# A change to a kernel

A Trainium2 kernel in raw Bass. Each change is traced through the code before it is run; then its result is given, and at the end why.

## The inputs

From the reference program:

~~~python
D_MODEL = 1024
BATCH = 1
SEQ = 256
DEPTH = 2
N_HEADS = 8
N_KV_HEADS = 2
HEAD_DIM = 64
ATTN_WIDTH = N_HEADS * HEAD_DIM
KV_WIDTH = N_KV_HEADS * HEAD_DIM
WINDOW = 128
BLOCK = 128
ROPE_DIM = HEAD_DIM // 4
ROPE_THETA = 500000.0
CONV_WIDTH = D_MODEL - ATTN_WIDTH
CONV_K = 3
MIX_WIDTH = ATTN_WIDTH + CONV_WIDTH
IN_WIDTH = ATTN_WIDTH + 2 * KV_WIDTH + 3 * CONV_WIDTH
SPLITS = (ATTN_WIDTH, ATTN_WIDTH + KV_WIDTH, ATTN_WIDTH + 2 * KV_WIDTH,
          ATTN_WIDTH + 2 * KV_WIDTH + CONV_WIDTH, ATTN_WIDTH + 2 * KV_WIDTH + 2 * CONV_WIDTH)
N_EXPERT_GROUPS = 4
EXPERTS_PER_GROUP = 8
N_EXPERTS = N_EXPERT_GROUPS * EXPERTS_PER_GROUP
TOP_K = 2
D_EXPERT = 512
MOE_BLOCK = 256
EPS = 1e-6
NEG_INF = -1e30
HEAD_DIM_2 = 128
ATTN_WIDTH_2 = N_HEADS * HEAD_DIM_2
IDX_HEADS = 16
IDX_DIM = 64
TOPK_MAX = 256
Q_BLOCK = 128
D_RNN = 1408
RNN_BLOCKS = 16
RNN_BLOCK_DIM = D_RNN // RNN_BLOCKS
CONV_WIDTH_2 = 4
LRU_C = 8.0
ROPE_THETA_2 = 10000.0
NORM_EPS = 1e-6
def setup_inputs(seed=0):
    out = dict(first_inputs(seed))
    for name, value in second_inputs(seed + 1).items():
        if name != "x":
            out[name + "_2"] = value
    return out
def setup_inputs(seed=0):
    import zlib
    import numpy as np
    out = dict(_drawn_inputs(seed))
    spreads = {}
    factors = {'attn_sink': 8.0,
     'norm_conv_out': 3.192,
     'b_router_group': 6.436,
     'b_router_expert': 4.127,
     'norm_g_2': 2.76,
     'conv_b_2': 3.291,
     'b_rg_2': 8.0,
     'b_ig_2': 8.0,
     'final_g_2': 2.78}
    for name, (base, spread) in spreads.items():
        noise = np.random.default_rng([zlib.crc32(name.encode()), seed]).standard_normal(out[name].shape)
        drawn = base * np.exp(spread * noise) if base else spread * noise
        out[name] = __import__('jax').numpy.asarray(drawn.astype(out[name].dtype))
    for name, factor in factors.items():
        out[name] = (out[name] * factor).astype(out[name].dtype)
    return out
~~~

## The kernel

This version passes the check below. Parts that the changes do not touch are left out, as marked.

~~~python
from contextlib import ExitStack
import numpy as np
import concourse.bass as bass
from concourse import mybir
F32 = mybir.dt.float32
F32R = mybir.dt.float32r
I32 = mybir.dt.int32
BF16 = mybir.dt.bfloat16
ALU = mybir.AluOpType
ACT = mybir.ActivationFunctionType
AX = mybir.AxisListType
P = 128
SEQ = 256
NT = SEQ // P
D = 1024
KD = D // P
DEPTH = 2
EPS = 1e-6
# ... lines 19 to 37 left out
ID = 64
TOPK = min(256, SEQ // 4)
RNN = 1408
RT = RNN // P
# ... lines 42 to 51 left out
BETWEEN = 2 * DEPTH
SECOND = BETWEEN + 1
FINAL = SECOND + DEPTH
FFN_STAGES = [2 * _layer + 1 for _layer in range(DEPTH)]
RING = 6
BESIDE = 1
RING2 = 4
CHUNKS = 4
EXTRA = 2
SLOT_F = 4096
# ... lines 62 to 67 stand in the diff
NBP = len(BLOCK_PAIRS)
COLS = {}
_at = 0
# ... lines 71 to 82 left out
def psum_tiles():
    names = []
    for layer in range(DEPTH):
# ... lines 86 to 101 left out
    for layer in range(DEPTH):
        names += [("hT", SECOND + layer, 0), ("hT", SECOND + layer, 1)]
        names += [("rope", layer, 0), ("hT", SECOND + layer, 2), ("hT", SECOND + layer, 3), ("rope", layer, 1)]
        for c in range(2, 14, 2):
            names += [("rope", layer, c), ("rope", layer, c + 1), ("ropeT", layer, c - 2), ("ropeT", layer, c - 1)]
# ... lines 107 to 114 stand in the diff
        for h in range(HEADS):
            names += [("S2", layer, h + 1)] if h + 1 < HEADS else []
            names += [("PT2", layer, h)]
            names += [("ga", layer, h + 1)] if h + 1 < HEADS else []
            names += [("Y2", layer, h)]
        names += [("mb", layer, j) for j in range(8)]
# ... lines 121 to 126 stand in the diff
    def __init__(self, eng, own, base=None):
        self.eng, self.own, self.base, self.n, self.last = eng, own, base or {}, {}, None
    def value(self, sem):
# ... lines 130 to 139 left out
    def settle(self):
        if self.last is not None:
            self.eng.wait_ge(*self.last)
def program(nc, x_in, cols_in, rows_in, rope1_in, gains_in, router_in, w_in, w_out, w_gate, w_up, w_down,
            positions, w_in2, w_lru, w_oa, w_or, w_o, out):
    with ExitStack() as ctx:
        def sem(name):
            return ctx.enter_context(nc.semaphore(name))
        ring = ctx.enter_context(nc.sbuf_tensor("ring", [P, RING2, SLOT_F], F32))
        x = ctx.enter_context(nc.sbuf_tensor("x", [P, NT, D], F32))
        with nc.sbuf_tensor("h", [P, NT, D], F32) as h:
            pass
        h_others = ctx.enter_context(nc.sbuf_tensor("h_others", [P, 2, NT, D], BF16))
        with nc.sbuf_tensor("hT", [P, KD, SEQ], F32) as hT:
            pass
        act_hi = ctx.enter_context(nc.sbuf_tensor("act_hi", [P, KD, SEQ], F32R))
# ... lines 156 to 158 left out
        before = ctx.enter_context(nc.sbuf_tensor("before", [P, P], F32))
# ... lines 160 to 172 left out
        stat = ctx.enter_context(nc.sbuf_tensor("stat", [P, 64], F32))
# ... lines 174 to 178 left out
        with nc.sbuf_tensor("work", [P, WORK], F32) as work:
# ... lines 180 to 245 left out
        ui = carve("b2", RT, SEQ)
# ... lines 247 to 268 left out
        def over_work(*parts, kind=F32R):
            got, over = [], 0
            with ExitStack() as once:
                for name, at, *shape in parts:
                    if at > over:
                        once.enter_context(nc.sbuf_tensor(f"below_{name}", [P, at - over], F32))
# ... lines 275 to 277 left out
        ui_hi_rest, merged_lo_t, ui_lo, gated = over_work(("ui_hi_rest", 6 * SEQ, RT - KD, SEQ),
# ... lines 279 to 285 left out
        ctx.enter_context(nc.sbuf_tensor("under_work", [P, WORK], F32))
        with nc.sbuf_tensor("ring_tail", [P, RING - RING2, SLOT_F], F32) as ring_tail:
            pass
        w_hi = ctx.enter_context(nc.sbuf_tensor("w_hi", [P, CHUNKS, 512], F32R))
        w_lo = ctx.enter_context(nc.sbuf_tensor("w_lo", [P, CHUNKS, 512], F32R))
        stream = ctx.enter_context(nc.sbuf_tensor("stream", [P, KD, 2, SEQ], F32R))
        hT_hi, hT_lo = stream[:, :, 0], stream[:, :, 1]
# ... lines 293 to 306 left out
        sumsq_ready = sem("sumsq_ready")
        mean_ready = sem("mean_ready")
# ... lines 309 to 342 left out
        chunk_hi = sem("chunk_hi")
# ... lines 344 to 347 left out
        rnn_gated = sem("rnn_gated")
        root_ready = sem("root_ready")
        hidden_ready = sem("hidden_ready")
        relu_ready = sem("relu_ready")
# ... lines 352 to 360 left out
        merged_lo = sem("merged_lo")
        ui_hi_ready = sem("ui_hi_ready")
        ui_lo_ready = sem("ui_lo_ready")
        gated_hi = sem("gated_hi")
        gated_lo = sem("gated_lo")
        def bank(name):
            return banks[TILE[name] % BANKS]
# ... lines 368 to 371 left out
        def full(eng, name):
            eng.wait_ge(psum_full[TILE[name] % BANKS], uses(name))
        def emptied(eng, name):
            eng.wait_ge(psum_read[TILE[name] % BANKS], uses(name))
        def col(layer, name, k, rows_=slice(0, P)):
# ... lines 377 to 387 left out
        GATE_TILES = [("gc", 0), ("gc", 1), ("u", 0), ("u", 1)] + [z for beside in BESIDE_HEAD[:6] for z in beside]
        PIECE_OF = {"gc": 2, "u": 3, "gb": 4}
        MIX_CHUNKS = ([(0, k, 1, 0, 512, ("q", 1) if k == KD - 1 else None) for k in range(KD)]
# ... lines 391 to 435 left out
        PROPE, PXR, PV, PLRU, PGR, PGA, PMB, PMA, PO = 0, 7, 10, 12, 14, 17, 19, 27, 35
# ... lines 437 to 444 left out
        def arrive2(eng, layer, j):
            at = layer * NB2 + j
            kind, _, n = B2_PIECES[j]
            eng.wait_ge(w_loaded["b2"][at % RING2], 16 * (at // RING2 + 1))
            if kind == "lru":
                return ring[:, at % RING2, 0:n].rearrange("p (b n) -> p b n", n=P)
            return piece(at % RING2, RT if kind == "or" else KD, n)
        def arrived_words(eng, layer, j):
            arrive2(eng, layer, j)
            return ring[:, (layer * NB2 + j) % RING2]
        SPLIT = ([(PROPE + c // 2, ("rope", c + 1), KD * 512) for c in range(2, 12, 2)]
                 + [(PXR, ("xr", 3), KD * 512), (PXR + 1, ("xr", 7), KD * 512), (PXR + 2, ("xr", 10), KD * 384)]
                 + [(PV, ("v", 1), KD * 512), (PV + 1, ("v", 3), KD * 512)]
                 + [(PGR, ("gr", 3), KD * 512), (PGR + 1, ("gr", 7), KD * 512), (PGR + 2, ("gr", 10), KD * 384)]
                 + [z for pc in range(4) for z in ((PMB + 2 * pc, None, KD * 256),
                                                   (PMB + 2 * pc + 1, ("mb", 2 * pc + 1), RT * 256))]
# ... lines 461 to 463 left out
        QXR, QV, QGR, QPAIR = 5, 8, 10, 13
        PAIRS = 8
        QO = QPAIR + 2 * PAIRS
        def chunks_of(q):
            return KD if SPLIT[q][2] == KD * 384 else -(-SPLIT[q][2] // 512)
        CHUNK0 = [sum(chunks_of(z) for z in range(q)) for q in range(len(SPLIT) + 1)]
        MARKED0 = [sum(chunks_of(z) - (SPLIT[z][1] is not None) for z in range(q)) for q in range(len(SPLIT) + 1)]
        def chunk(layer, q, c):
            return layer * CHUNK0[-1] + CHUNK0[q] + c
        def chunk_left(eng, g):
            layer, r = divmod(g, CHUNK0[-1])
            q = next(z for z in range(len(SPLIT)) if r < CHUNK0[z + 1])
            c, tile = r - CHUNK0[q], SPLIT[q][1]
            if tile is not None and c == chunks_of(q) - 1:
                full(eng, (tile[0], layer, tile[1]))
            else:
                eng.wait_ge(chunk_used, layer * MARKED0[-1] + MARKED0[q] + c + 1)
        def chunk_words(words, q, c):
            n = SPLIT[q][2]
            return words[:, c * 512:min(c * 512 + 512, n)]
# ... lines 484 to 486 left out
        PER_PAIR = 6
# ... lines 488 to 655 left out
        def _(act):
# ... lines 657 to 661 left out
            def square(stage, t):
                S(act.activation(h[:, t], x[:, t], ACT.Square, accum_out=stat[:, t:t + 1]), sumsq_ready)
            def copy_hT(stage, *tiles):
                for j in tiles:
                    full(act, ("hT", stage, j))
                    act.copy(hT_part(j), bank(("hT", stage, j))[:].rearrange("p (a b) -> p a b", b=P)
                             ).then_inc(psum_read[TILE[("hT", stage, j)] % BANKS], 1)
            def empty(name, dst, src, func=ACT.Copy, **kw):
                full(act, name)
                act.activation(dst, src, func, **kw).then_inc(psum_read[TILE[name] % BANKS], 1)
# ... lines 672 to 681 left out
            for layer in range(DEPTH):
                def round_chunks(cs):
                    for c in cs:
                        src = mix_weights(act, layer, c)
                        if layer * NMC + c >= CHUNKS:
                            mix_left(act, layer, c)
                        act.copy(mix_part(w_hi, layer, c), src).then_inc(mix_hi, 1)
                def round_hT(j):
                    full(act, ("hT", 2 * layer, j))
                    act.copy(hT_hi[:, 4 * (j % 2):4 * (j % 2) + 4, j // 2 * P:(j // 2 + 1) * P],
                             bank(("hT", 2 * layer, j))[:].rearrange("p (a b) -> p a b", b=P)).then_inc(x_hi1, 1)
# ... lines 693 to 722 left out
                def exponentials(hh):
                    act.wait_ge(negmax, layer * HEADS + hh + 1)
                    st = stat[:, 16 + 8 * (hh % 2):24 + 8 * (hh % 2)]
                    for qb in range(NT):
                        S(act.activation(s1[:, hh % 2, qb], s1[:, hh % 2, qb], ACT.Exp, bias=st[:, 2 + qb:3 + qb],
                                         accum_out=st[:, 4 + qb:5 + qb]))
# ... lines 729 to 738 left out
                for hh in range(HEADS):
# ... lines 740 to 743 left out
                    for nm, j in BESIDE_HEAD[hh]:
# ... lines 745 to 752 left out
                        else:
                            half = done_tiles - len(GATE_TILES)
# ... lines 755 to 775 left out
                act.activation(stat[:, 40:42], stat[:, 38:40], ACT.Exp).then_inc(route_exp_out, 1)
                load_gain(2 * layer + 2)
                if layer == DEPTH - 1:
                    full(act, ("rank", layer, 0))
                    act.dma_start(gain_second, gains_in[SECOND]).then_inc(gain_second_loaded, 16)
                M = moe[layer]
                def turn(i, first):
                    def m_full(m):
                        act.wait_ge(M[f"full{4 + m % 4}"], i * PER_BANK + (m // 4 + 1))
# ... lines 785 to 788 left out
                    for p in range(4):
# ... lines 790 to 792 left out
                        act.copy(gathered(0), m_bank(m)[:]).then_inc(M[f"read{4 + m % 4}"], 1)
                        if first and layer == 0 and p == 1:
                            second_block_tables()
                        if first and p == 0:
                            for t in range(NT):
                                act.copy(h_thirds[0][:, t], h[:, t]).then_inc(M["part1"], 1)
                            for t in range(NT):
                                act.wait_ge(M["rest1"], NT)
                                act.copy(h_thirds[1][:, t], h_rest[:, t]).then_inc(M["part2"], 1)
# ... lines 802 to 810 left out
                        act.copy(hidT, m_bank(m)[:]).then_inc(M[f"read{4 + m % 4}"], 1)
# ... lines 812 to 817 left out
                turn(0, True)
                act.wait_ge(trips_ready, layer + 1)
# ... lines 820 to 825 stand in the diff
            for layer in range(DEPTH):
                stage = SECOND + layer
# ... lines 828 to 836 stand in the diff
                    emptied(act, ("hT", stage, j))
                act.copy(hT_hi, hT[:]).then_inc(hT_hi_ready, 1)
                def round_weights(q, k0, k1):
                    w = arrive2(act, layer, SPLIT[q][0])
                    for k in range(k0, k1):
                        g = chunk(layer, q, k)
                        if g >= CHUNKS:
                            chunk_left(act, g - CHUNKS)
                        act.copy(w_hi[:, g % CHUNKS, 0:w.shape[2]], w[:, k]).then_inc(chunk_hi, 1)
                def empty_ropeT(c):
                    name = ("ropeT", layer, c)
                    if c < 12:
                        dst = (qT, kT, iqT)[c // 4]
                        pc, t = (c % 4) // 2, c % 2
# ... lines 851 to 855 left out
                def empty_v(j):
                    pc, t = j // 2, j % 2
# ... lines 858 to 867 left out
                round_weights(QXR, CHUNKS, KD)
                for q in (QXR, QXR + 1, QXR + 2):
                    round_weights(q + 1, 0, CHUNKS)
                    for j in range(4 * (q - QXR), min(4 * (q - QXR) + 4, RT)):
# ... lines 872 to 887 stand in the diff
                for j in range(RT):
                    emptied(act, ("xr", layer, j))
                for part, js in enumerate((range(0, 5), range(5, 8), range(8, RT))):
                    for j in js:
# ... lines 892 to 908 left out
                def silu_gates(j):
                    if j >= 8:
                        act.wait_ge(rnn_gated, RT * layer + j - 7)
# ... lines 912 to 929 stand in the diff
                for j in range(8, RT):
                    silu_gates(j)
                exponentials2(0)
                gate(0)
                for hh in range(HEADS):
                    empty(("PT2", layer, hh), pT2[:, hh % 2], bank(("PT2", layer, hh))[:, 0:3 * P])
# ... lines 936 to 963 stand in the diff
                            emptied(act, (nm, layer, j - 2) if j >= 2 else ("mb", layer, 6 + j))
                        S(act.activation(s2.rearrange("p a b -> p (a b)")[:, (j % 2) * SEQ:(j % 2 + 1) * SEQ],
                                         bank((nm, layer, j))[:, 0:SEQ], ACT.Sigmoid), sig_ready)
                    if pair == 0:
                        for half in range(2):
                            act.wait_ge(attn_gated, 2 * layer + half + 1)
                            act.copy(gated[:, 0, 4 * half:4 * half + 4], qT[:, 4 * half:4 * half + 4]).then_inc(gated_hi, 1)
                    if nm == "ma":
                        round_merged(j0)
                        round_merged(j0 + 1)
                    if pair + 1 < PAIRS:
# ... lines 975 to 984 stand in the diff
            def mean_square(stage, t):
                dve.wait_ge(sumsq_ready, NT * stage + t + 1)
                dve.tensor_scalar(stat[:, 2 + t:3 + t], stat[:, t:t + 1], 1.0 / D, EPS, ALU.mult, ALU.add
                                  ).then_inc(mean_ready, 1)
            def root_known(stage, t):
                dve.wait_ge(rstd_ready, NT * stage + t + 1 + min((stage + 1) // 2, DEPTH))
            def scale_rows(stage, t, dst=h, k0=0, k1=KD):
                if stage == SECOND:
                    dve.wait_ge(gain_second_loaded, 16)
                else:
                    dve.wait_ge(gain_loaded, 16 * (stage + (stage < SECOND)))
                by_row = "p (q k) -> p q k"
                into, of, by = dst[:, t], x[:, t], gain_second if stage == SECOND else gain[:]
                if stage in FFN_STAGES:
                    into = into.rearrange("p (k q) -> p q k", k=KD)[:, :, k0:k1]
                    of, by = of.rearrange(by_row, k=KD)[:, :, k0:k1], by.rearrange(by_row, k=KD)[:, :, k0:k1]
                S(dve.scalar_tensor_tensor(out=into, in0=of, scalar=stat[:, 4 + t:5 + t], in1=by,
                                           op0=ALU.mult, op1=ALU.mult), h_ready if k1 == KD else None)
            def normalise(stage, t, dst=h):
                mean_square(stage, t)
                root_known(stage, t)
                scale_rows(stage, t, dst)
            def last_hT(stage):
                name = ("hT", stage, 3)
                full(dve, name)
                dve.tensor_copy(hT_part(3), bank(name)[:].rearrange("p (a b) -> p a b", b=P)
                                ).then_inc(psum_read[TILE[name] % BANKS], 1)
# ... lines 1012 to 1062 left out
            def rest_of_chunks(layer, cs):
                for c in cs:
                    src = mix_weights(dve, layer, c)
# ... lines 1066 to 1068 left out
            def first_mixer(layer):
                stage = 2 * layer
                for j in range(4):
                    name, part = ("hT", stage, j), (slice(4 * (j % 2), 4 * (j % 2) + 4), slice(j // 2 * P, (j // 2 + 1) * P))
                    dve.wait_ge(x_hi1, 4 * layer + j + 1)
                    dve.tensor_tensor(hT_lo[:, part[0], part[1]], bank(name)[:].rearrange("p (a b) -> p a b", b=P),
                                      hT_hi[:, part[0], part[1]], ALU.subtract).then_inc(psum_read[TILE[name] % BANKS], 1)
# ... lines 1076 to 1301 left out
            def experts(layer):
# ... lines 1303 to 1325 left out
                def turn(i, cur, nxt, first):
# ... lines 1327 to 1332 left out
                    for p in range(4):
# ... lines 1334 to 1364 left out
                        for hf in range(2):
# ... lines 1366 to 1369 left out
                            dve.scalar_tensor_tensor(out=y_lo[:, cs], in0=m_bank(m)[:], scalar=slot_gate, in1=y_hi[:, cs],
                                                     op0=ALU.mult, op1=ALU.subtract).then_inc(M[f"read{4 + m % 4}"], 1)
# ... lines 1372 to 1385 left out
            def second(layer):
# ... lines 1387 to 1393 left out
                dve.tensor_tensor(hT_lo, hT[:], hT_hi, ALU.subtract).then_inc(hT_lo_ready, 1)
                for c in range(14):
# ... lines 1396 to 1400 left out
                    half = HD2 // 2 if c < 8 else ID // 2
                    t0 = 0 if c < 8 else HD2 // 2
                    nh = 512 // (2 * half) if c < 12 else 1
                    src = bank(name)[:, 0:nh * 2 * half].rearrange("p (h s d) -> p h s d", h=nh, s=2)
# ... lines 1405 to 1443 left out
                def rest_of_weights(q, k0, k1):
                    w = arrive2(dve, layer, SPLIT[q][0])
                    n = w.shape[2]
                    for k in range(k0, k1):
                        g = chunk(layer, q, k)
                        dve.wait_ge(chunk_hi, g + 1)
                        dve.tensor_tensor(w_lo[:, g % CHUNKS, 0:n], w[:, k], w_hi[:, g % CHUNKS, 0:n], ALU.subtract
                                          ).then_inc(chunk_lo, 1)
                for j in range(12):
                    name = ("dots", layer, j)
                    dve.wait_ge(relu_ready, 12 * layer + j + 1)
                    for piece_ in range(4 if j < 4 else 2):
                        if j < 4:
                            hd = 8 * (j // 2) + 2 * piece_ + j % 2
                            acc, src, qb = wk[:, 0, 0:P], bank(name)[:, piece_ * P:(piece_ + 1) * P], 0
                        else:
                            jj = j - 4
                            hd = 4 * (jj // 2) + 2 * piece_ + jj % 2
                            acc, src, qb = wk[:, 0, P:], bank(name)[:, piece_ * SEQ:(piece_ + 1) * SEQ], 1
# ... lines 1463 to 1490 left out
                for part, js in enumerate((slice(0, 5), slice(5, 8), slice(8, RT))):
                    emptied(dve, ("gates", layer, js.stop - 1))
                    if part == 2:
                        rest_of_weights(QGR, CHUNKS, KD)
                    S(dve.tensor_tensor(ui[:, js], ui[:, js], xc[:, js], ALU.mult))
                    S.settle()
# ... lines 1497 to 1521 stand in the diff
                    b = hh % 2
                    full(dve, name)
                    if hh >= 2:
                        full(dve, ("PT2", layer, hh - 2))
# ... lines 1526 to 1545 left out
                def rest_of_words(q, c0=0, c1=None):
                    words = arrived_words(dve, layer, SPLIT[q][0])
                    for c in range(c0, chunks_of(q) if c1 is None else c1):
                        g = chunk(layer, q, c)
                        dve.wait_ge(chunk_hi, g + 1)
                        src = chunk_words(words, q, c)
                        n = src.shape[1]
                        dve.tensor_tensor(w_lo[:, g % CHUNKS, 0:n], src, w_hi[:, g % CHUNKS, 0:n], ALU.subtract
                                          ).then_inc(chunk_lo, 1)
# ... lines 1555 to 1560 stand in the diff
                    gated_hidden(j)
                for hh in range(HEADS):
# ... lines 1563 to 1584 stand in the diff
                        if nm == "mb":
                            S.marks(dve.tensor_tensor(merged[:, j], sig[j % 2], bank(name)[:, SEQ:], ALU.mult),
                                    psum_read[TILE[name] % BANKS], uses(name))
# ... lines 1588 to 1593 left out
                    if pair == 0:
                        for half in range(2):
                            hs = slice(4 * half, 4 * half + 4)
                            dve.wait_ge(gated_hi, 2 * layer + half + 1)
                            dve.tensor_tensor(gated[:, 1, hs], qT[:, hs], gated[:, 0, hs], ALU.subtract).then_inc(gated_lo, 1)
                    if nm == "ma":
                        rest_of_merged(j0)
                        rest_of_merged(j0 + 1)
                    if pair + 1 < PAIRS:
# ... lines 1603 to 1618 stand in the diff
            S(dve.tensor_scalar(causal[:, 2 * P:], before[:], NEG, None, ALU.mult))
            S.settle()
            for layer in range(DEPTH):
# ... lines 1622 to 1630 left out
        def _(pe):
            def claim(name):
                if TILE[name] >= BANKS:
                    pe.wait_ge(psum_read[TILE[name] % BANKS], uses(name) - 1)
            def done(mm, name):
                mm.then_inc(psum_full[TILE[name] % BANKS], 1)
            def keep_clock(name, n):
                claim(name)
                for _ in range(n):
                    pe.matmul(bank(name)[:, 0:P], zeros[:], ones[:], start=True, stop=True)
            def turn_h(stage, t, idle=0):
                if idle > 0:
                    after_experts = stage == SECOND or (stage > 0 and stage % 2 == 0)
                    keep_clock(next(("hT", stage, j) for j in range(2 * t, 4)
                                    if not after_experts or TILE[("hT", stage, j)] % BANKS >= MOE_BANKS), idle)
                pe.wait_ge(h_ready, NT * stage + t + 1)
                for j in (2 * t, 2 * t + 1):
                    name = ("hT", stage, j)
                    claim(name)
                    for k in range(4):
# ... lines 1651 to 1658 stand in the diff
                    mm = pe.matmul(bank(name)[:, 0:n], hT[:, k, t * P:(t + 1) * P], w[:, k, 0:n],
                                   start=(k == 0), stop=(k == KD - 1))
                done(mm, name)
# ... lines 1662 to 1675 left out
            for layer in range(DEPTH):
                def split_chunk(dst, x_hi, x_lo, c, kk, first, last):
                    hi, lo = mix_part(w_hi, layer, c)[:, kk], mix_part(w_lo, layer, c)[:, kk]
# ... lines 1679 to 1683 left out
                def query_half(half, t):
                    for k in range(half * KD // 2, (half + 1) * KD // 2):
                        chunk_made(k)
                        ts = slice(t * P, (t + 1) * P)
# ... lines 1688 to 1703 left out
                for c in range(4):
                    chunk_made(MC_KV + c)
                    for t in range(NT):
                        ts = slice(t * P, (t + 1) * P)
# ... lines 1708 to 1715 left out
                def gate_tile(nm, j):
# ... lines 1717 to 1719 left out
                    for half, c in enumerate(gate_chunks(GATE_TILES.index((nm, j)))):
                        chunk_made(c)
                        for kk in range(KD // 2):
                            k = half * KD // 2 + kk
                            hi, lo = mix_part(w_hi, layer, c)[:, kk], mix_part(w_lo, layer, c)[:, kk]
# ... lines 1725 to 1733 left out
                for j in range(3):
                    name = ("qkT", layer, j)
                    claim(name)
                    for k in range(2):
                        for t in range(NT):
                            src = (qkv[:, t, (2 * j + k) * P:(2 * j + k + 1) * P] if j < 2 else
# ... lines 1740 to 1754 left out
                def mixer_out(i):
                    hf, t, part = OUT1[i]
                    name = ("out1", layer, i)
                    claim(name)
                    ts = slice(t * P, (t + 1) * P)
# ... lines 1760 to 1960 left out
            for layer in range(DEPTH):
# ... lines 1962 to 2003 left out
                def split_pair(pair, hi, lo, val_ready):
                    nm, j0 = ("mb", 2 * pair) if pair < 4 else ("ma", 2 * pair - 8)
                    names = [(nm, layer, j0), (nm, layer, j0 + 1)]
                    for name in names:
                        claim(name)
                    for part in range(2):
                        q = QPAIR + 2 * pair + part
                        x_hi, x_lo = (hT_hi, hT_lo) if part == 0 else (hi, lo)
                        if part == 1:
                            pe.wait_ge(*val_ready)
                        nk = SPLIT[q][2] // 256
                        for c in range(chunks_of(q)):
                            g = chunk(layer, q, c)
                            pe.wait_ge(chunk_lo, g + 1)
                            for k in range(2 * c, min(2 * c + 2, nk)):
                                for f in range(2):
                                    dst = bank(names[f])[:, part * SEQ:(part + 1) * SEQ]
                                    fs = slice((k % 2) * 256 + f * P, (k % 2) * 256 + (f + 1) * P)
                                    kw = dict(stop=(k == nk - 1), skip_group_check=True)
                                    hi_k, lo_k = x_hi(k) if callable(x_hi) else x_hi[:, k], x_lo[:, k]
                                    pe.matmul(dst, w_hi[:, g % CHUNKS, fs], hi_k, start=(k == 0), **kw)
                                    pe.matmul(dst, w_hi[:, g % CHUNKS, fs], lo_k, start=False, **kw)
                                    mm = pe.matmul(dst, w_lo[:, g % CHUNKS, fs], hi_k, start=False, **kw)
                                    if part == 1 and k == nk - 1:
# ... lines 2028 to 2056 stand in the diff
                        split_product(c // 2 - 1)
                    else:
                        w = arrive2(pe, layer, PROPE + 6)
                        for t in range(NT):
                            by_token(("rope", layer, c + t), w, P, t)
                    turn_rope(c - 2)
                    turn_rope(c - 1)
                turn_rope(12)
# ... lines 2065 to 2074 stand in the diff
                    cnt, w_ = (4, P) if j < 4 else (2, SEQ)
                    for k in range(cnt):
                        for odd in range(2):
# ... lines 2078 to 2080 left out
                                hd, qb = 4 * ((j - 4) // 2) + 2 * k + odd, 1
                            r = slice(64 * odd, 64 * odd + 64)
                            mm = pe.matmul(bank(names[odd])[:, k * w_:(k + 1) * w_], iqT[r, hd // 2, qb * P:(qb + 1) * P],
# ... lines 2084 to 2090 stand in the diff
                for j in range(RT):
                    name = ("gates", layer, j)
                    claim(name)
# ... lines 2094 to 2117 left out
                for hh in range(HEADS):
# ... lines 2119 to 2133 left out
                    pe.matmul(bank(yn)[:, 0:SEQ], vv[:, 0, hs], pT2[:, b, 0:SEQ], start=True, stop=False)
                    done(pe.matmul(bank(yn)[:, P:SEQ], vv[:, 1, hs], pT2[:, b, 2 * P:], start=False, stop=True), yn)
                pe.wait_ge(rnn_gated, RT * (layer + 1))
# ... lines 2137 to 2147 stand in the diff
    whole = np.zeros((RNN, RNN), w.dtype)
    for b in range(RB):
        whole[b * RBD:(b + 1) * RBD, b * RBD:(b + 1) * RBD] = w[b]
# ... lines 2151 to 2189 left out
~~~

## The check

Each version is built for the chip and then run in the instruction-level simulator with its race detector on. The run must end, and the outputs must be finite and agree with the reference within bounds. A version can fail by a data race, a semaphore race, a deadlock, NaN or inf, wrong values, a read of memory that it has not written, or a refusal by the build. The simulator fills memory that was never written with NaN and refuses most reads of bytes that still belong to an earlier tile.

## Change 1, to the kernel above

~~~diff
--- before.py
+++ after.py
@@ -62,6 +62,7 @@
 BANKS = 8
 IDLE_START, IDLE_EXPERTS, IDLE_BETWEEN, IDLE_ROUTER, IDLE_PICKS = 11, 16, 36, 22, 4
 IDLE_ROWS, IDLE_FIRST = 4, 8
+IDLE_LAYER = 6
 MOE_BANKS = 4
 BLOCK_PAIRS = [(j, i) for j in range(RT) for i in range(RT)
                if i * P < -(-(j + 1) * P // RBD) * RBD and (i + 1) * P > (j * P // RBD) * RBD]
@@ -107,8 +108,9 @@
         names += [("ropeT", layer, 12), ("ropeT", layer, 13)]
         names += [("xr", layer, j) for j in range(RT)]
         names += [("v", layer, j) for j in range(2)]
-        names += [("dots", layer, j) for j in range(12)]
+        names += [("dots", layer, j) for j in range(6)]
         names += [("v", layer, j) for j in range(2, 4)]
+        names += [("dots", layer, j) for j in range(6, 12)]
         names += [("gates", layer, j) for j in range(RT)]
         names += [("gr", layer, j) for j in range(RT)]
         names += [("S2", layer, 0), ("ga", layer, 0)]
@@ -121,6 +123,8 @@
         names += [("ma", layer, j) for j in range(8)]
         names += [("out2", layer, j) for j in range(4)]
     return {name: n for n, name in enumerate(names)}
+BY_CHUNK = [(k, t) for k in range(KD) for t in range(NT)]
+ROWS_LAST = BY_CHUNK[0:NT * CHUNKS] + [(k, t) for t in range(NT) for k in range(CHUNKS, KD)]
 TILE = psum_tiles()
 assert len(TILE) == max(TILE.values()) + 1
 class Steps:
@@ -820,6 +824,9 @@
                 more = act.value_load(trips_i[0:1, 1:2], min_val=GROUPS - 1, max_val=GROUPS * ROUNDS - 1)
                 with act.Fori(0, more) as j:
                     turn(j + 1, False)
+            def square_rest(layer, t):
+                emptied(act, ("out2", layer, 2 + t))
+                S(act.activation(h[:, t, 512:], x[:, t, 512:], ACT.Square, accum_out=stat[:, t:t + 1]), sumsq_ready)
             for t in range(NT):
                 act.wait_ge(moe[DEPTH - 1]["x_ready"], t + 1)
                 square(BETWEEN, t)
@@ -828,9 +835,9 @@
                 for t in range(NT):
                     if layer == 0:
                         act.wait_ge(h_ready, NT * BETWEEN + t + 1)
+                        square(stage, t)
                     else:
-                        emptied(act, ("out2", layer - 1, 2 + t))
-                    square(stage, t)
+                        square_rest(layer - 1, t)
                     copy_hT(stage, *((0, 1) if t == 0 else (2,)))
                 load_gain(stage + 1)
                 for j in range(4):
@@ -872,16 +879,21 @@
                         full(act, ("xr", layer, j))
                         act.copy(xr[:, j, TAPS2 - 1:], bank(("xr", layer, j))[:, 0:SEQ]).then_inc(xr_half, 1)
                     round_weights(q + 1, CHUNKS, KD)
+                def relu_dots(*js):
+                    for j in js:
+                        name = ("dots", layer, j)
+                        full(act, name)
+                        act.activation(bank(name)[:], bank(name)[:], ACT.Relu).then_inc(relu_ready, 1)
+                relu_dots(0, 1)
                 round_weights(QV + 1, 0, CHUNKS)
                 empty_v(0)
                 empty_v(1)
-                for j in range(12):
-                    name = ("dots", layer, j)
-                    full(act, name)
-                    act.activation(bank(name)[:], bank(name)[:], ACT.Relu).then_inc(relu_ready, 1)
+                relu_dots(2, 3, 4, 5)
                 round_weights(QV + 1, CHUNKS, KD)
+                relu_dots(6, 7, 8, 9)
                 empty_v(2)
                 empty_v(3)
+                relu_dots(10, 11)
                 act.wait_ge(roped2, 14 * (layer + 1))
                 round_weights(QGR, 0, CHUNKS)
                 act.wait_ge(decay_ready, 1)
@@ -912,18 +924,31 @@
                     elif j == 4:
                         act.wait_ge(topk_done, layer + 1)
                     empty(("gr", layer, j), gate_words[:, j % 8], bank(("gr", layer, j))[:, 0:SEQ], ACT.Silu)
-                for q in (QGR, QGR + 1):
-                    if q > QGR:
-                        round_weights(q + 1, 0, CHUNKS)
-                    for j in range(4 * (q - QGR), 4 * (q - QGR) + 4):
-                        silu_gates(j)
-                    round_weights(q + 1, CHUNKS, KD)
+                round_weights(QGR + 1, CHUNKS, KD)
+                for j in range(4):
+                    silu_gates(j)
+                round_weights(QGR + 2, 0, CHUNKS)
+                for j in range(4, 8):
+                    silu_gates(j)
+                round_weights(QGR + 2, CHUNKS, KD)
                 def exponentials2(hh):
                     act.wait_ge(negmax2, layer * HEADS + hh + 1)
                     st = stat[:, 16 + 8 * (hh % 2):24 + 8 * (hh % 2)]
                     b = hh % 2
                     S(act.activation(s2[:, b, 0:P], s2[:, b, 0:P], ACT.Exp, bias=st[:, 2:3], accum_out=st[:, 4:5]))
                     S(act.activation(s2[:, b, P:], s2[:, b, P:], ACT.Exp, bias=st[:, 3:4], accum_out=st[:, 5:6]), exps2)
+                def round_words(q, c0=0, c1=None):
+                    words = arrived_words(act, layer, SPLIT[q][0])
+                    for c in range(c0, chunks_of(q) if c1 is None else c1):
+                        g = chunk(layer, q, c)
+                        chunk_left(act, g - CHUNKS)
+                        src = chunk_words(words, q, c)
+                        act.copy(w_hi[:, g % CHUNKS, 0:src.shape[1]], src).then_inc(chunk_hi, 1)
+                def round_hidden(part):
+                    act.wait_ge(rnn_gated, RT * (layer + 1))
+                    dst, src = ((act_hi[:, 0:CHUNKS], ui[:, 0:CHUNKS]), (act_hi[:, CHUNKS:], ui[:, CHUNKS:KD]),
+                                (ui_hi_rest[:], ui[:, KD:]))[part]
+                    act.copy(dst, src).then_inc(ui_hi_ready, 1)
                 act.wait_ge(hidden_ready, layer + 1)
                 def gate(hh):
                     empty(("ga", layer, hh), ga_all[:, hh], bank(("ga", layer, hh))[:, 0:SEQ])
@@ -936,28 +961,23 @@
                     if hh + 1 < HEADS:
                         exponentials2(hh + 1)
                         gate(hh + 1)
-                def round_words(q, c0=0, c1=None):
-                    words = arrived_words(act, layer, SPLIT[q][0])
-                    for c in range(c0, chunks_of(q) if c1 is None else c1):
-                        g = chunk(layer, q, c)
-                        chunk_left(act, g - CHUNKS)
-                        src = chunk_words(words, q, c)
-                        act.copy(w_hi[:, g % CHUNKS, 0:src.shape[1]], src).then_inc(chunk_hi, 1)
+                    if 1 <= hh < 4:
+                        round_hidden(hh - 1)
+                    elif 4 <= hh < 6:
+                        round_words(QPAIR, 2 * (hh - 4), 2 * (hh - 4) + 2)
                 def round_merged(k):
                     act.wait_ge(merged_ready, KD * layer + k + 1)
                     act.copy(act_hi[:, k], merged[:, k]).then_inc(merged_hi, 1)
-                round_words(QPAIR)
-                act.wait_ge(rnn_gated, RT * (layer + 1))
-                act.copy(act_hi[:], ui[:, 0:KD]).then_inc(ui_hi_ready, 1)
-                act.copy(ui_hi_rest[:], ui[:, KD:]).then_inc(ui_hi_ready, 1)
                 round_words(QPAIR + 1)
                 emptied(act, ("ga", layer, HEADS - 1))
                 for half in range(2):
+                    if half == 1:
+                        round_words(QPAIR + 2, 0, 1)
                     g = ga_all[:, 4 * half:4 * half + 4]
                     S(act.activation(g, g, ACT.Silu), silu_ga)
                 for pair in range(PAIRS):
                     nm, j0 = ("mb", 2 * pair) if pair < 4 else ("ma", 2 * pair - 8)
-                    round_words(QPAIR + 2 * pair + 2, 0, CHUNKS)
+                    round_words(QPAIR + 2 * pair + 2, 1 if pair == 0 else 0, CHUNKS)
                     for j in (j0, j0 + 1):
                         full(act, (nm, layer, j))
                         if pair > 0:
@@ -975,10 +995,14 @@
                         round_words(QPAIR + 2 * pair + 3)
                     else:
                         round_words(QO, CHUNKS)
-                        round_words(QO + 1)
+                        round_words(QO + 1, 0, CHUNKS)
+                        for t in range(NT):
+                            emptied(act, ("out2", layer, t))
+                            S(act.activation(h[:, t, 0:512], x[:, t, 0:512], ACT.Square, accum_out=stat[:, 8 + t:9 + t]),
+                              sumsq_ready)
+                        round_words(QO + 1, CHUNKS)
             for t in range(NT):
-                emptied(act, ("out2", DEPTH - 1, 2 + t))
-                square(FINAL, t)
+                square_rest(DEPTH - 1, t)
         @block.vector
         def _(dve):
             S = Steps(dve, own_dve)
@@ -1497,25 +1521,23 @@
                     dve.wait_ge(kept_ready, 3 * layer + part + 1)
                     S(dve.scalar_tensor_tensor(out=ui[:, js], in0=ra[:, js], scalar=1.0, in1=ui[:, js],
                                                op0=ALU.add, op1=ALU.mult))
-                rest_of_weights(QGR + 1, 0, CHUNKS)
+                rest_of_weights(QGR + 1, 0, KD)
                 S.settle()
                 dve.wait_ge(root_ready, layer + 1)
                 S(dve.tensor_tensor(ui, ui, tanh_a, ALU.mult))
-                rest_of_weights(QGR + 1, CHUNKS, KD)
+                rest_of_weights(QGR + 2, 0, CHUNKS)
                 S.settle()
                 for j in range(RT):
-                    if j == RT // 2:
-                        rest_of_weights(QGR + 2, 0, CHUNKS)
+                    if j == 3:
+                        rest_of_weights(QGR + 2, CHUNKS, CHUNKS + 2)
+                    elif j == 5:
+                        rest_of_weights(QGR + 2, CHUNKS + 2, KD)
                     S(dve.tensor_tensor_scan(xc[:, j], ra[:, j], ui[:, j], 0.0, ALU.mult, ALU.add),
                       hidden_ready if j == RT - 1 else None)
-                rest_of_weights(QGR + 2, CHUNKS, KD)
                 gate_words = roped.rearrange("p a b -> p (a b)").rearrange("p (a b) -> p a b", a=8)
                 def gated_hidden(j):
                     emptied(dve, ("gr", layer, j))
                     S(dve.tensor_tensor(ui[:, j], xc[:, j], gate_words[:, j % 8], ALU.mult), rnn_gated)
-                S.settle()
-                for j in range(3):
-                    gated_hidden(j)
                 def logits(hh):
                     name = ("S2", layer, hh)
                     st = stat[:, 16 + 8 * (hh % 2):24 + 8 * (hh % 2)]
@@ -1555,6 +1577,14 @@
                 def rest_of_merged(k):
                     dve.wait_ge(merged_hi, KD * layer + k + 1)
                     dve.tensor_tensor(merged_lo_t[:, k], merged[:, k], act_hi[:, k], ALU.subtract).then_inc(merged_lo, 1)
+                def rest_of_hidden(part):
+                    ks, hi = ((slice(0, CHUNKS), act_hi[:, 0:CHUNKS]), (slice(CHUNKS, KD), act_hi[:, CHUNKS:]),
+                              (slice(KD, RT), ui_hi_rest[:]))[part]
+                    dve.wait_ge(ui_hi_ready, 3 * layer + part + 1)
+                    dve.tensor_tensor(ui_lo[:, ks], ui[:, ks], hi, ALU.subtract).then_inc(ui_lo_ready, 1)
+                S.settle()
+                for j in range(3):
+                    gated_hidden(j)
                 logits(0)
                 weights(0)
                 for j in range(3, RT):
@@ -1563,22 +1593,23 @@
                     if hh + 1 < HEADS:
                         logits(hh + 1)
                         weights(hh + 1)
-                    else:
-                        rest_of_words(QPAIR)
                     attended(hh)
-                for part, (ks, hi) in enumerate(((slice(0, KD), act_hi[:]), (slice(KD, RT), ui_hi_rest[:]))):
-                    dve.wait_ge(ui_hi_ready, 2 * layer + part + 1)
-                    dve.tensor_tensor(ui_lo[:, ks], ui[:, ks], hi, ALU.subtract).then_inc(ui_lo_ready, 1)
+                    if 2 <= hh < 5:
+                        rest_of_hidden(hh - 2)
+                    elif 5 <= hh < 7:
+                        rest_of_words(QPAIR, 2 * (hh - 5), 2 * (hh - 5) + 2)
                 rest_of_words(QPAIR + 1)
                 S.settle()
                 for half in range(2):
+                    if half == 1:
+                        rest_of_words(QPAIR + 2, 0, 1)
                     dve.wait_ge(silu_ga, 2 * layer + half + 1)
                     y = qT[:, 4 * half:4 * half + 4]
                     S(dve.tensor_tensor(y, y, ga_all[:, 4 * half:4 * half + 4], ALU.mult), attn_gated)
                 sig = [s2.rearrange("p a b -> p (a b)")[:, b * SEQ:(b + 1) * SEQ] for b in range(2)]
                 for pair in range(PAIRS):
                     nm, j0 = ("mb", 2 * pair) if pair < 4 else ("ma", 2 * pair - 8)
-                    rest_of_words(QPAIR + 2 * pair + 2, 0, CHUNKS)
+                    rest_of_words(QPAIR + 2 * pair + 2, 1 if pair == 0 else 0, CHUNKS)
                     for j in (j0, j0 + 1):
                         name = (nm, layer, j)
                         dve.wait_ge(sig_ready, layer * 16 + 2 * pair + j - j0 + 1)
@@ -1603,16 +1634,36 @@
                         rest_of_words(QPAIR + 2 * pair + 3)
                     else:
                         rest_of_words(QO, CHUNKS)
-                        rest_of_words(QO + 1)
-                for i in range(4):
+                        rest_of_words(QO + 1, 0, CHUNKS)
+                def add_out(i):
                     name = ("out2", layer, i)
                     pc, t = i // 2, i % 2
                     full(dve, name)
                     xs = x[:, t, pc * 512:(pc + 1) * 512]
                     S.marks(dve.tensor_tensor(xs, bank(name)[:], xs, ALU.add), psum_read[TILE[name] % BANKS], uses(name))
-                    if pc == 1:
-                        S.settle()
-                        normalise(stage + 1, t)
+                def mean_of_halves(t):
+                    dve.wait_ge(sumsq_ready, NT * (stage + 1) + NT * layer + NT + t + 1)
+                    dve.scalar_tensor_tensor(out=stat[:, 2 + t:3 + t], in0=stat[:, t:t + 1], scalar=1.0 / D,
+                                             in1=stat[:, 8 + t:9 + t], op0=ALU.mult, op1=ALU.add).then_inc(mean_ready, 1)
+                for t in range(NT):
+                    add_out(t)
+                rest_of_words(QO + 1, CHUNKS)
+                dve.wait_ge(sumsq_ready, NT * (stage + 1) + NT * layer + NT)
+                S(dve.tensor_scalar(stat[:, 8:10], stat[:, 8:10], 1.0 / D, EPS, ALU.mult, ALU.add))
+                add_out(2)
+                S.settle()
+                mean_of_halves(0)
+                if layer + 1 == DEPTH:
+                    add_out(3)
+                    S.settle()
+                root_known(stage + 1, 0)
+                scale_rows(stage + 1, 0)
+                if layer + 1 < DEPTH:
+                    add_out(3)
+                    S.settle()
+                mean_of_halves(1)
+                root_known(stage + 1, 1)
+                scale_rows(stage + 1, 1)
             S(dve.tensor_scalar(slot_number, iota_f[:], 1.0, None, ALU.add))
             S(dve.tensor_scalar(causal[:, 0:P], before[:], NEG, None, ALU.mult))
             S(dve.memset(causal[:, P:2 * P], 0.0))
@@ -1651,8 +1702,9 @@
                         f = 4 * (j % 2) + k
                         mm = pe.transpose(bank(name)[:, k * P:(k + 1) * P], h[:, t, f * P:(f + 1) * P], ident[:])
                     done(mm, name)
-                for j in (2 * t, 2 * t + 1):
-                    emptied(pe, ("hT", stage, j))
+                if stage < SECOND:
+                    for j in (2 * t, 2 * t + 1):
+                        emptied(pe, ("hT", stage, j))
             def by_token(name, w, n, t):
                 claim(name)
                 for k in range(KD):
@@ -2028,29 +2080,45 @@
                                         done(mm, names[f])
                             if part == 0 or c < chunks_of(q) - 1:
                                 mm.then_inc(chunk_used, 1)
-                def split_product(q, ready=None, x_hi=hT_hi, x_lo=hT_lo):
+                def split_product(q, ready=None, x_hi=hT_hi, x_lo=hT_lo, order=BY_CHUNK):
                     nm, last = SPLIT[q][1]
                     names = [(nm, layer, last - 1), (nm, layer, last)]
-                    for name in names:
-                        claim(name)
-                    for k in range(KD):
+                    if order[0][0] == 0:
+                        for name in names:
+                            claim(name)
+                    for k, t in order:
                         g = chunk(layer, q, k)
                         pe.wait_ge(chunk_lo, g + 1)
                         if ready is not None:
                             pe.wait_ge(ready, KD * layer + k + 1)
-                        for t in range(NT):
-                            dst, ts = bank(names[t])[:], slice(t * P, (t + 1) * P)
-                            pe.matmul(dst, x_hi[:, k, ts], w_hi[:, g % CHUNKS], start=(k == 0), stop=False)
-                            pe.matmul(dst, x_lo[:, k, ts], w_hi[:, g % CHUNKS], start=False, stop=False)
-                            mm = pe.matmul(dst, x_hi[:, k, ts], w_lo[:, g % CHUNKS], start=False, stop=(k == KD - 1))
-                            if k == KD - 1:
-                                done(mm, names[t])
-                        if k < KD - 1:
+                        dst, ts = bank(names[t])[:], slice(t * P, (t + 1) * P)
+                        pe.matmul(dst, x_hi[:, k, ts], w_hi[:, g % CHUNKS], start=(k == 0), stop=False)
+                        pe.matmul(dst, x_lo[:, k, ts], w_hi[:, g % CHUNKS], start=False, stop=False)
+                        mm = pe.matmul(dst, x_hi[:, k, ts], w_lo[:, g % CHUNKS], start=False, stop=(k == KD - 1))
+                        if k == KD - 1:
+                            done(mm, names[t])
+                        elif t == NT - 1:
                             mm.then_inc(chunk_used, 1)
-                w = arrive2(pe, layer, PROPE)
-                for t in range(NT):
-                    turn_h(SECOND + layer, t, IDLE_BETWEEN if layer == 0 and t == 0 else 0)
-                    by_token(("rope", layer, t), w, 512, t)
+                def first_product(t, k0, k1):
+                    name, w = ("rope", layer, t), arrive2(pe, layer, PROPE)
+                    if k0 == 0:
+                        claim(name)
+                    for k in range(k0, k1):
+                        if k % 4 == 0:
+                            emptied(pe, ("hT", SECOND + layer, 2 * t + k // 4))
+                        mm = pe.matmul(bank(name)[:], hT[:, k, t * P:(t + 1) * P], w[:, k], start=(k == 0), stop=(k == KD - 1))
+                    if k1 == KD:
+                        done(mm, name)
+                if layer == 0:
+                    keep_clock(("hT", SECOND, next(j for j in range(4) if TILE[("hT", SECOND, j)] % BANKS >= MOE_BANKS)),
+                               IDLE_BETWEEN)
+                else:
+                    keep_clock(("hT", SECOND + layer, 0), IDLE_LAYER)
+                turn_h(SECOND + layer, 0)
+                first_product(0, 0, 6)
+                turn_h(SECOND + layer, 1)
+                first_product(0, 6, KD)
+                first_product(1, 0, KD)
                 pe.wait_ge(hT_lo_ready, layer + 1)
                 for c in range(2, 14, 2):
                     if c < 12:
@@ -2065,10 +2133,7 @@
                 turn_rope(13)
                 for q in range(3):
                     split_by_feature(QXR + q, 4 * q, min(4 * q + 4, RT))
-                split_product(QV)
-                for c in range(8, 14):
-                    emptied(pe, ("ropeT", layer, c))
-                for j in range(0, 12, 2):
+                def indexer_dots(j):
                     names = [("dots", layer, j), ("dots", layer, j + 1)]
                     for n_ in names:
                         claim(n_)
@@ -2084,7 +2149,19 @@
                                            ikT[r, 0:w_], start=True, stop=True)
                             if k == cnt - 1:
                                 done(mm, names[odd])
-                split_product(QV + 1)
+                first_chunks, last_chunks = BY_CHUNK[0:NT * CHUNKS], BY_CHUNK[NT * CHUNKS:]
+                split_product(QV, order=first_chunks)
+                for c in range(8, 14):
+                    emptied(pe, ("ropeT", layer, c))
+                indexer_dots(0)
+                split_product(QV, order=last_chunks)
+                indexer_dots(2)
+                indexer_dots(4)
+                split_product(QV + 1, order=first_chunks)
+                indexer_dots(6)
+                indexer_dots(8)
+                split_product(QV + 1, order=last_chunks)
+                indexer_dots(10)
                 wr, wi = arrive2(pe, layer, PLRU), arrive2(pe, layer, PLRU + 1)
                 for j in range(RT):
                     emptied(pe, ("xr", layer, j))
@@ -2137,11 +2214,11 @@
                 def ui_hi(k):
                     return act_hi[:, k] if k < KD else ui_hi_rest[:, k - KD]
                 for pair in range(4):
-                    split_pair(pair, ui_hi, ui_lo, (ui_lo_ready, 2 * layer + 2))
+                    split_pair(pair, ui_hi, ui_lo, (ui_lo_ready, 3 * layer + 3))
                 for pair in range(4, PAIRS):
                     split_pair(pair, gated[:, 0], gated[:, 1], (gated_lo, 2 * layer + 2))
                 split_product(QO, merged_lo, act_hi, merged_lo_t)
-                split_product(QO + 1, merged_lo, act_hi, merged_lo_t)
+                split_product(QO + 1, merged_lo, act_hi, merged_lo_t, ROWS_LAST)
 def _columns(v):
     return v.reshape(-1, P).T
 def _block_diagonal(w):
~~~

### Trace

1. Hunks in order.
- `IDLE_LAYER = 6`: a count of idle matmuls.
- `psum_tiles`: dots 0 to 5, then v 2 and 3, then dots 6 to 11.
- `BY_CHUNK`, `ROWS_LAST`: orders of (k, t).
- ACT: `square_rest` on half rows, and `stat[:, 8+t]` as a second accumulator.
- ACT: relus interleaved with the V rounding; gr rounding regrouped; hidden and QPAIR rounding moved into the heads.
- ACT: first-half squares before the last chunks of QO+1.
- DVE: QGR rests moved, `rest_of_hidden` in three parts inside the heads, `add_out` and `mean_of_halves`.
- PE: `turn_h` loses its emptied waits for second-block stages; `split_product` takes an order; `first_product` is split; dots interleave with V; the `ui_lo_ready` target becomes 3 per layer.

2. PSUM order. Put v0 in bank b. Then v1 is b+1 and dots 0..5 are b+2..b+7. v2 and v3 return to b and b+1, and dots 6..11 to b+2..b+7. PE claims in that order: QV first half (v0, v1), dots 0-1, QV second half, dots 2-5, QV+1 first half (v2, v3), dots 6-9, QV+1 second half, dots 10-11. The later halves start at k=4, so `if order[0][0] == 0` skips a second claim. Open V groups and dots occupy different banks, so a dots `start=True` cannot clear V's bits; the Trainium skill's PSUM page limits that clearing to the written bank.

3. Can ACT and PE block each other here? QV chunks 4..7 are rounded before the dots and need QV 0..3 used, which PE's first half gives. `relu_dots(0, 1)` needs dots 0-1, which PE issues next. QV+1 chunks 0..3 need QV chunks 4..7 left, the last by full v1; PE's second half gives that. v2 needs v0 emptied, which `empty_v(0)` does without needing any later dots. QV+1 4..7 need QV+1 0..3 used, after dots 5. Relus 6..9 need only dots that PE issues before its QV+1 second half, and relus 10, 11 follow `empty_v(3)`. No ACT-PE cycle appears.

4. DVE joins that chain: it consumes dots in order. PE now needs QV+1 4..7 low parts before dots 10. If DVE made them only after its dots loop, DVE at j=10 and PE would wait on each other. The rest of that loop is left out, so the place of these rests cannot be settled. Any place before j=6 for the first four and before j=10 for the last four is safe on ACT's new order. This stays open.

5. `split_product` marks. Default order: chunk_used at t=1 for k=0..6, seven marks, matching MARKED0's 8 chunks minus 1. ROWS_LAST: k=0..3 for both rows, then t=0 k=4..7, then t=1 k=4..7. Marks again occur only with t=1, k=0..6. out2 2 is done at (7, 0) and out2 3 at (7, 1). Refilling waits on t=1 marks or full out2 3, so neither row's chunk can be overwritten early.

6. First product. hT tiles 0 and 1 hold k 0..3 and 4..7 of row 0. `emptied(..., 2*t + k//4)` fires at k=0 and k=4, before the first read of each half; k=6,7 resume after both. PE claims hT0, hT1, rope0, hT2, hT3, rope1, exactly the listed order. The waits removed from `turn_h` therefore return here. ACT copies 0 and 1 after its t=0 square, then squares t=1, so h_ready for row 1 does not depend on PE's remaining work. `keep_clock` claims the same bank and uses queue order on PE.

7. QGR. ACT rounds QGR+1 4..7 before silu 0..3. It needs QGR+1 0..3 consumed, and tiles gr4..7 claim banks of gates 7..10, all earlier tiles. QGR+2 0..3 needs full gr7, independent of silu. gr8..10 reuse gr0..2, whose silus precede. DVE makes QGR+2 4..5 at scan j=3, waiting on ACT after silu 4..7, hence on `topk_done`. Its increment is left out; printed code gives no increment after those scans. Silu 8, 9, 10 wait for rnn_gated 1, 2, 3, and three `gated_hidden` calls precede `logits(0)`. That supply suffices.

8. Hidden split. ACT at hh=1,2,3 waits rnn_gated 11*(layer+1), and DVE finishes `gated_hidden(10)` before its head loop. Parts bring ui_hi_ready to 3*layer+1..3; DVE waits the same values at hh=2,3,4. PE waits 3*layer+3. `act_hi[:, 0:4]`, `[4:8]` and the three rest tiles cover 11. Aliasing: `act_hi` is laid over hT, whose last second-block reads precede the gates. `ui_hi_rest` and `ui_lo` lie over work and are now written during attention; the carve lines under them are left out, so whether an attention buffer lies there is not shown.

9. QPAIR has 1024*2/512 = 4 chunks: ACT 0-1 at hh=4, 2-3 at hh=5; DVE at hh=5, 6. Their chunk_left targets are QGR+2 4..7, finished by full gr10. QPAIR+1 has six chunks; 4 and 5 need PE to use its 0 and 1, which needs ui_lo, already made in the heads. QPAIR+2 chunk 0 needs QPAIR+1 chunk 2, and the pair loop starts at 1 for pair 0 on both engines. Counts of chunk_hi and chunk_lo remain in order.

10. Half sums. Before layer 0's end sumsq is NT*(stage+1); the first halves make it +2 and the rests +3, +4, as waited. Layer 1 starts at NT*(SECOND+1)+4, equal to NT*(stage+1)+NT with stage one larger; then +2, and +3, +4. ACT reads the first half after `emptied(out2 t)`, and the second after out2 2+t. `S(tensor_scalar(stat[:, 8:10]...))` is followed by `add_out(2)` and a settle before `mean_of_halves(0)` reads it. Does one settle cover both? It waits on the later DVE instruction, and VectorE's queue is strict FIFO, so the earlier one has finished. The sum is s0/D + s1/D + EPS, the intended mean.

11. Ending order. ACT rounds QO+1 0..3, squares, then rounds 4..7; DVE rests 0..3, adds 0-1, rests 4..7. ACT's emptied wait precedes no rounding that DVE's adds need. In layer 0, mean 1 waits for `square_rest(…,1)` after ACT copies hT 0-1, which need row 0's h_ready; DVE scales row 0 first. `scale_rows` writes `h[:, t]` only after ACT's squares there are counted. Whether other code keeps live values in stat 8 and 9 is left out.

12. Weighing. No printed line yields a fault. The riskiest new dependence is dots 10 behind the QV+1 second half, only possibly a hang since its rest lines are unseen. The riskiest shown access is the earlier `act_hi` overwrite, closed by `act.wait_ge(rnn_gated, RT * (layer + 1))`. The forecast is a pass, with deadlock the main alternative and an overlay race behind it.

Verdict before the run: it passes the check (chance of passing: 68 in 100).

### Result

The version failed with a data race.

~~~text
RaceCondition: Single-core race (core 0)
WRITE(act_hi) without proper synchronization with prior op READ(hT) which is PE instruction #5915, but this WRITE is only synchronized with PE instructions through #5907.
Prior Instruction I-12338 :  PE Matmult wait:S[psum_read_1]>=26 out=[dt.float32@bank1_set:[[512, 128], [1, 256]]] in=[dt.float32@hT_set:[[2048, 128], [1, 256]], dt.float32@ring_set+4480:[[16384, 128], [1, 128]]] start_tensor_calc=True stop_tensor_calc=False tile_size=(128, 128) tile_position=(0, 0) 
Current Instruction I-2457 : ACT TensorCopy wait:S[rnn_gated]>=11 out=[dt.float32r@act_hi_set:[[2048, 128], [1, 1024]]] in=[dt.float32@work_set+8488:[[18240, 128], [1, 1024]]]  update:S[ui_hi_ready]++1
~~~

## Trying a fix

The message sets ACT's write of `act_hi`, 1024 elements, against PE's earlier read of `hT`. That write is `round_hidden(0)`, waiting only on `rnn_gated` 11. The read has 256 columns of `hT` and 128 columns of `ring` at 4480, which is slot 1, column 384. `PGA` is 17 and 17 % 4 is 1, so it is likely the product of `("ga", 0, 3)`. ACT reaches `round_hidden(0)` at `hh == 1`, having seen only ga tiles 0 to 2 full. Moving the rounding from behind the head loop set this off; steps 6 and 8 took `hT` for finished too early. Part 1 overlays the other half of `hT` and has the same slip. ACT must first pass `gate(HEADS - 1)`, which happens at `hh == 6`. Rounding there stays in the heads and needs no new semaphore. DVE's rests move behind it, to head 7.

~~~diff
--- before.py
+++ after.py
@@ -962,6 +962,7 @@
                         exponentials2(hh + 1)
                         gate(hh + 1)
-                    if 1 <= hh < 4:
-                        round_hidden(hh - 1)
+                    if hh == 6:
+                        for part in range(3):
+                            round_hidden(part)
                     elif 4 <= hh < 6:
                         round_words(QPAIR, 2 * (hh - 4), 2 * (hh - 4) + 2)
@@ -1595,6 +1596,7 @@
                         weights(hh + 1)
                     attended(hh)
-                    if 2 <= hh < 5:
-                        rest_of_hidden(hh - 2)
+                    if hh == 7:
+                        for part in range(3):
+                            rest_of_hidden(part)
                     elif 5 <= hh < 7:
                         rest_of_words(QPAIR, 2 * (hh - 5), 2 * (hh - 5) + 2)
~~~

At `hh == 6` ACT has waited for full ga tile 7, so every ga read of `hT` precedes both `act_hi` writes. The three increments of `ui_hi_ready` and the targets stay. ACT's roundings wait for nothing of the later heads, and DVE takes them after `attended(7)`, so no cycle arises. The remaining risks are `ui_hi_rest` and `ui_lo` over unseen work buffers, the unseen place of the QV+1 rests, and the half sums in `stat`. A pass is more likely than not. Chance of passing: 70 in 100.

The patched version passed the check.

The run confirms the order of `act_hi` after `hT`; it tested both hunks together, and no chip ran it. The patch cures the fault but also holds `ui_hi_rest`, which does not lie over `hT`, until head 6. It gives up the spread over ACT's heads 1 to 3 and DVE's 2 to 4. "steps 6 and 8 took `hT` for finished" is half false: step 6 says nothing of its last read, step 8 does. The ga tile was a marked guess at left-out lines.

## Why change 1 failed

A write over shared bytes must follow the last read of the old bytes. `with nc.sbuf_tensor("hT", ...) as hT: pass` gives the space back before `act_hi` is allocated. `rnn_gated` counts DVE products, not PE's reads. Before the change the whole copy stood behind the head loop, where `gate(7)` had already waited for the last ga tile.

A chip would be exposed too (not run): the Trainium skill's architecture page says that engines synchronise only through semaphores, so the later ga tiles could read rounded hidden values as `hT`.

The trace in hindsight. Step 8 went wrong: "`act_hi` is laid over hT, whose last second-block reads precede the gates." It saw the overlay but assumed the last reader. Printed lines pointed against it, though the ga matmuls themselves are left out: `names += [("ga", layer, h + 1)]` puts ga tiles inside the head loop. The split numbering leaves them out: `QXR, QV, QGR, QPAIR = 5, 8, 10, 13` has three QGR entries and then QPAIR, although `PGA` exists. So ga is not a split product, which points to raw ring words times `hT` while the heads run.

Step 12 repeated the error by closing the overwrite with `act.wait_ge(rnn_gated, RT * (layer + 1))`. DVE's `gated_hidden` raises that semaphore after waiting on the gr tiles, and it says nothing of PE's later ga reads. Setting the old copy, after `gate(7)`, beside the new one, after `gate(2)`, would have shown the lost order.

Step 4's open question about the V rests is not a fault: the patch leaves those lines alone, and the patched version passed.

To carry over. When a write into a buffer laid over another one is moved earlier, list every later reader of the old bytes, here the ga tiles, and check that the writer's waits cover the last of them. A wait on the new data's producer covers it only where the producer's own work is ordered after that last read.
